# A change to a kernel

A Trainium2 kernel in Tile for eight cores. Each change is traced through the code before it is run; then its result is given, and at the end why.

## The inputs

From the reference program:

~~~python
D_MODEL = 1024
BATCH = 1
SEQ = 1024
DEPTH = 1
HEAD_DIM = 64
MIX_WIDTH = D_MODEL
ATTN_WIDTH = MIX_WIDTH // 2
FOURIER_WIDTH = MIX_WIDTH - ATTN_WIDTH
N_FOURIER_GROUPS = FOURIER_WIDTH // HEAD_DIM
N_Q_HEADS = ATTN_WIDTH // HEAD_DIM
Q_PER_KV = 4
N_KV_HEADS = N_Q_HEADS // Q_PER_KV
KV_WIDTH = N_KV_HEADS * HEAD_DIM
IN_PROJ_WIDTH = FOURIER_WIDTH + ATTN_WIDTH + 2 * KV_WIDTH
WINDOW = 128
BLOCK = 128
N_BUCKETS = 32
MAX_DISTANCE = 128
N_EXPERTS = 16
CAPACITY_FACTOR = 2
D_EXPERT = 1024
N_ADA = 6
EPS = 1e-6
kernel_name = "hybrid_fourier_window_gqa_ec_moe_block"
_drawn_inputs = setup_float32
def setup_float32(seed: int = 0) -> dict:
    key = jax.random.key(0)
    ks = jax.random.split(key, 18)
    f32 = jnp.float32
    nrm = lambda k, shape, s: jax.random.normal(k, shape, f32) * s
    L, D = DEPTH, D_MODEL
    return {
        "x": nrm(ks[0], (BATCH, SEQ, D), 1.0),
        "c": nrm(ks[1], (BATCH, D), 1.0),
        "rel_bias": nrm(ks[2], (N_BUCKETS, N_Q_HEADS), 0.5),
        "w_ada": nrm(ks[3], (L, D, N_ADA * D), 0.5 * D ** -0.5),
        "b_ada": nrm(ks[4], (L, N_ADA * D), 0.02),
        "norm_mix_g": 1.0 + nrm(ks[5], (L, D), 0.02),
        "norm_ffn_g": 1.0 + nrm(ks[6], (L, D), 0.02),
        "w_in": nrm(ks[7], (L, D, IN_PROJ_WIDTH), D ** -0.5),
        "w_fourier": nrm(ks[8], (L, N_FOURIER_GROUPS, HEAD_DIM, HEAD_DIM), HEAD_DIM ** -0.5),
        "b_fourier": nrm(ks[9], (L, N_FOURIER_GROUPS, HEAD_DIM), 0.02),
        "q_norm_g": 1.0 + nrm(ks[10], (L, HEAD_DIM), 0.02),
        "k_norm_g": 1.0 + nrm(ks[11], (L, HEAD_DIM), 0.02),
        "sink": nrm(ks[12], (L, N_Q_HEADS), 1.0),
        "w_out": nrm(ks[13], (L, MIX_WIDTH, D), MIX_WIDTH ** -0.5),
        "w_router": nrm(ks[14], (L, D, N_EXPERTS), D ** -0.5),
        "w_gate": nrm(ks[15], (L, N_EXPERTS, D, D_EXPERT), D ** -0.5),
        "w_up": nrm(ks[16], (L, N_EXPERTS, D, D_EXPERT), D ** -0.5),
        "w_down": nrm(ks[17], (L, N_EXPERTS, D_EXPERT, D), D_EXPERT ** -0.5),
    }
def setup_float32(seed=0):
    import zlib
    import numpy as np
    out = dict(_drawn_inputs(seed))
    spreads = {}
    factors = {'rel_bias': 4.848,
     'b_ada': 3.583,
     'norm_mix_g': 8.0,
     'norm_ffn_g': 8.0,
     'b_fourier': 8.0,
     'q_norm_g': 8.0,
     'k_norm_g': 8.0,
     'sink': 8.0}
    for name, (base, spread) in spreads.items():
        noise = np.random.default_rng([zlib.crc32(name.encode()), seed]).standard_normal(out[name].shape)
        drawn = base * np.exp(spread * noise) if base else spread * noise
        out[name] = __import__('jax').numpy.asarray(drawn.astype(out[name].dtype))
    for name, factor in factors.items():
        out[name] = (out[name] * factor).astype(out[name].dtype)
    return out
def setup_inputs():
    return {k: jnp.asarray(v).astype(jnp.bfloat16) for k, v in setup_float32(0).items()}
~~~

## The kernel

This version passes the check below. Parts that the changes do not touch are left out, as marked.

~~~python
import numpy as np
from concourse import bass, mybir
A = mybir.AluOpType
AF = mybir.ActivationFunctionType
AX = mybir.AxisListType
BF = mybir.dt.bfloat16
F16 = mybir.dt.float16
F32 = mybir.dt.float32
ALL8 = ("core_a", "core_b", "hbm")
NEG = -1e30
EPS = 1e-6
SYNC = mybir.DependencyInfo(mybir.DependencyClass.Sync, mybir.DependencyReason.DATA)
I32 = mybir.dt.int32
GROUP = [list(range(8))]
def input_shard_spec():
    return {
        "w_ada": (None, None, ALL8),
        "b_ada": (None, ALL8),
        "w_gate": (None, ALL8, None, None),
        "w_up": (None, ALL8, None, None),
        "w_down": (None, ALL8, None, None),
    }
# ... lines 23 to 51 left out
def kernel(tc, ins, outs):
# ... lines 53 to 59 left out
    scr = nc.dram_tensor("bias_rows", [8, 512], BF)
    V, S, G, T, Y = nc.vector, nc.scalar, nc.gpsimd, nc.tensor, nc.sync
    def after(later, earlier):
        tc.add_manual_dep(later.ins, earlier.ins.name, SYNC, reason="keep the DMA engines free for an exchange")
        return later
    order = tc.manual_schedule(engines={mybir.EngineType.PE, mybir.EngineType.SP, mybir.EngineType.DVE, mybir.EngineType.Activation, mybir.EngineType.Pool})
    with tc.sbuf_pool(name="keep", bufs=1) as keep, tc.psum_pool(name="ps", bufs=4) as pp, \
            tc.psum_pool(name="pt", bufs=2) as ptt, tc.psum_pool(name="ph", bufs=2) as phh, order:
        def bank(dt=F32):
            return pp.tile([128, 512 if dt == F32 else 1024], dt, name="ps")
        def tbank(dt=F32):
            return ptt.tile([128, 512 if dt == F32 else 1024], dt, name="pt")
        def hbank(dt=F32):
            return phh.tile([128, 512 if dt == F32 else 1024], dt, name="ph")
        wg = [keep.tile([128, 8, 1024], BF, name=f"wg{e}") for e in range(2)]
        wu = [keep.tile([128, 8, 1024], BF, name="wu0"), None]
        xn_all = [keep.tile([128, 8, 256], F16, name=f"xn_all{c}") for c in range(4)]
        x1 = keep.tile([128, 1024], F32, name="x1")
        g2b = keep.tile([128, 1024], F32, name="g2b")
        aff_r = keep.tile([128, 8, 3], F32, name="aff_r")
        mod_all = keep.tile([128, 8, 6], F32, name="mod_all")
        u_all = keep.tile([128, 8, 512], F16, name="u_all")
        G2 = keep.tile([128, 8], F32, name="G2")
        mod16 = keep.tile([128, 48], F16, name="mod16")
        id16 = keep.tile([128, 128], F16, name="id16")
        idbf = keep.tile([128, 128], BF, name="idbf")
        id32 = keep.tile([128, 128], F32, name="id32")
        flip = keep.tile([128, 128], BF, name="flip")
        iota = keep.tile([128, 128], F16, name="iota")
        pidx = keep.tile([128, 1], F32, name="pidx")
        eps = keep.tile([128, 1], F32, name="eps")
        ones16 = keep.tile([128, 8], F16, name="ones16")
        half16 = keep.tile([128, 1], F16, name="half16")
        code = keep.tile([128, 8, 2], I32, name="code")
        mod = mod_all[:].rearrange("p r j -> p (r j)")
        def diag_like(t, pattern_step, base, op, cm):
            V.memset(t[:], 1.0)
            G.affine_select(out=t[:], in_=t[:], compare_op=op, fill=0.0, base=base,
                            pattern=[[pattern_step, 128]], channel_multiplier=cm)
        one_cm = tc.sbuf_pool(name="one", bufs=1)
        rot_cm = tc.sbuf_pool(name="rot", bufs=3)
        with tc.collective(replica_groups=GROUP, shared_outs=[mod_all[:], u_all[:], aff_r[:]] + [t[:] for t in xn_all], sems=7) as cc, \
                one_cm as one, rot_cm as rot:
            c8 = one.tile([128, 8], BF, name="c8")
            S.dma_start(out=c8[:], in_=ins["c"][0].rearrange("(p k) -> p k", p=128))
            wada = one.tile([128, 8, 768], BF, name="wada")
# ... lines 106 to 110 left out
            bada = one.tile([1, 768], BF, name="bada")
            S.dma_start(out=bada[:], in_=ins["b_ada"][:, :])
            rb = one.tile([33, 8], BF, name="rb")
            V.memset(rb[32:33], NEG)
            S.dma_start(out=rb[0:32], in_=ins["rel_bias"][:, :])
            oh = one.tile([33, 512], F16, name="oh")
            S.dma_start(out=oh[:], in_=oh_d[:, :])
            xt = one.tile([128, 3, 1024], BF, name="xt")
# ... lines 119 to 122 left out
            small = one.tile([32, 128], BF, name="small")
            V.memset(small[:], 0.0)
            brow = one.tile([8, 512], BF, name="brow")
# ... lines 126 to 140 left out
            def rsqrt(dst, src, scale):
                S.activation(out=dst, in_=src, func=AF.Ln, scale=scale, bias=eps[:])
                S.activation(out=dst, in_=dst, func=AF.Exp, scale=-0.5)
            ce = one.tile([128, 8], F32, name="ce")
# ... lines 145 to 148 left out
            ca = one.tile([128, 8], F16, name="ca")
# ... lines 150 to 154 left out
            mps = hbank()
            def modulate(ks):
                for k in ks:
                    for j in range(6):
                        T.matmul(mps[:, j:j + 1], lhsT=wada[:, k, j * 128:j * 128 + 128], rhs=ca[:, k:k + 1],
                                 start=(k == 0 and j == 0), stop=False, skip_group_check=True)
            modulate(range(4))
            xss = one.tile([128, 3], F32, name="xss")
            xrs = one.tile([128, 3], F32, name="xrs")
            dg = one.tile([128, 3, 128], F16, name="dg")
            xnT = one.tile([128, 8, 384], F16, name="xnT")
            hT = one.tile([128, 8, 384], F16, name="hT")
            def norm(t):
                junk = rot.tile([128, 1024], BF, name="junk")
                if t:
                    S.activation(out=junk[:], in_=xt[:, t], func=AF.Square, accum_out=xss[:, t:t + 1])
                else:
                    V.scalar_tensor_tensor(out=junk[:], in0=xt[:, t], scalar=1.0, in1=xt[:, t], op0=A.mult, op1=A.mult, accum_out=xss[:, t:t + 1])
            def factor(t):
                rsqrt(xrs[:, t:t + 1], xss[:, t:t + 1], 1.0 / 1024)
                V.tensor_scalar(out=dg[:, t], in0=id16[:], scalar1=xrs[:, t:t + 1], scalar2=None, op0=A.mult)
            def turn_x(t):
                for half in range(2):
                    tps = bank()
                    for i in range(4):
                        d = half * 4 + i
                        T.matmul(tps[:, i * 128:(i + 1) * 128], lhsT=xt[:, t, d * 128:(d + 1) * 128], rhs=dg[:, t], start=True, stop=True)
                    dst = xnT[:, half * 4:half * 4 + 4, t * 128:(t + 1) * 128]
                    if half == 0:
                        V.tensor_copy(dst, tps[:].rearrange("p (a b) -> p a b", a=4))
                    else:
                        S.copy(dst, tps[:].rearrange("p (a b) -> p a b", a=4))
# ... lines 187 to 197 left out
            mod_me = one.tile([128, 6], F32, name="mod_me")
# ... lines 199 to 202 left out
            win = one.tile([128, 8, 1280], BF, name="win")
            w_in = ins["w_in"][0].rearrange("(k p) e -> p k e", p=128)
            dc = one.tile([128, 256], F16, name="dc")
            Y.dma_start(out=dc[:], in_=dc_d[:, :])
            wf = one.tile([128, 4, 128], BF, name="wf")
            V.memset(wf[:], 0.0)
# ... lines 209 to 214 left out
            bias = one.tile([128, 8, 384], BF, name="bias")
            Y.dma_start(out=bias[:], in_=bass.AP(scr[:, :].tensor, 0, [[1, 128], [512, 8], [1, 384]]))
            sink = one.tile([128, 8], BF, name="sink")
            Y.dma_start(out=sink[:], in_=ins["sink"][0].partition_broadcast(128))
            edge = one.tile([128, 2], F32, name="edge")
            Y.dma_start(out=edge[:], in_=edge_d[bass.ds(pid, 1), :].to_broadcast([128, 2]))
            Y.dma_start(out=win[:, :, 0:512], in_=w_in[:, :, 0:512])
            wr = one.tile([128, 8, 16], BF, name="wr")
            Y.dma_start(out=wr[:], in_=ins["w_router"][0].rearrange("(k p) e -> p k e", p=128))
            cs = one.tile([128, 8, 256], F16, name="cs")
# ... lines 225 to 227 left out
            vec = one.tile([128, 32], F32, name="vec")
            V.tensor_copy(vec[:], sps[:, 0:32])
            qk_g = one.tile([128, 1], F32, name="qk_g")
            V.scalar_tensor_tensor(out=qk_g[:], in0=vec[:, 20:21], scalar=0.125, in1=vec[:, 21:22], op0=A.mult, op1=A.mult)
            ab = one.tile([128, 4, 256], F16, name="ab")
# ... lines 233 to 238 left out
            G1 = one.tile([128, 8], F32, name="G1")
# ... lines 240 to 247 left out
            v_sb = one.tile([128, 3, 128], F16, name="v_sb")
            kT = one.tile([128, 384], F16, name="kT")
            kss = one.tile([128, 14], F32, name="kss")
            kn = one.tile([128, 3, 128], F16, name="kn")
# ... lines 252 to 257 left out
            sqk = one.tile([128, 3, 128], F32, name="sqk")
            sqq = one.tile([128, 512], F32, name="sqq")
            u_me = one.tile([128, 512], F16, name="u_me")
# ... lines 261 to 270 left out
            for d in range(8):
                T.matmul(qps[:], lhsT=hT[:, d, 128:256], rhs=win[:, d, 512:1024], start=(d == 0), stop=(d == 7))
            ktp = tbank(F16)
            for t in range(3):
                T.transpose(ktp[:, t * 128:(t + 1) * 128], kn[:, t], id16[:])
            S.copy(kT[:], ktp[:, 0:384])
# ... lines 277 to 281 left out
            qpair = one.tile([128, 4, 2, 64], F16, name="qpair")
# ... lines 283 to 285 left out
            for b, n in ((0, 2), (1, 1)):
                S.copy(v_sb[:, 2 * b:2 * b + n], ksrc[b][:, 0:n, 128:256])
            inc = cc.remote_dma_broadcast_einops(u_all[:], u_me[:], remote_sem=cc.sems[1], repeat="R p c -> S p R c")
            cc.wait_inc(cc.sems[1], inc, acquire=[u_all[:]])
            wout = one.tile([128, 8, 1024], BF, name="wout")
# ... lines 291 to 296 left out
            qT = one.tile([128, 4, 128], F16, name="qT")
# ... lines 298 to 301 left out
            mx = one.tile([128, 8], F32, name="mx")
            nm = one.tile([128, 8], F32, name="nm")
            den = one.tile([128, 8], F32, name="den")
            yps = hbank()
            prs, lpss = {}, {}
            yT = one.tile([128, 8, 128], F16, name="yT")
            cu = one.tile([128, 4, 256], F16, name="cu")
            gates = {}
            def spread(h):
                lpss[h] = bank()
                T.matmul(lpss[h][:, 0:384], lhsT=flip[:], rhs=bias[:, h], start=True, stop=False)
            def logits(h):
                kv, i = h // 4, h % 4
                lo = slice(64 * kv, 64 * kv + 64)
                lps = lpss.pop(h)
                T.matmul(lps[:, 0:384], lhsT=qT[lo, i], rhs=kT[lo, :], start=False, stop=True)
                gates[h] = V.tensor_reduce(out=mx[:, h:h + 1], in_=lps[:, 0:384], op=A.max, axis=AX.X)
                V.tensor_scalar(out=nm[:, h:h + 1], in0=mx[:, h:h + 1], scalar1=sink[:, h:h + 1], scalar2=-1.0, op0=A.max, op1=A.mult)
                prs[h] = rot.tile([128, 384], F16, name="pr", bufs=5)
                S.activation(out=prs[h][:], in_=lps[:, 0:384], func=AF.Exp, bias=nm[:, h:h + 1], accum_out=den[:, h:h + 1])
            def weigh(h):
                kv = h // 4
                lo = slice(64 * kv, 64 * kv + 64)
                ptp = tbank(F16)
                for t in range(3):
                    T.transpose(ptp[:, t * 128:(t + 1) * 128], prs[h][:, t * 128:(t + 1) * 128], id16[:])
                pT = rot.tile([128, 384], F16, name="pT", bufs=4)
                if h % 2:
                    S.copy(pT[:], ptp[:, 0:384])
                else:
                    V.tensor_copy(pT[:], ptp[:, 0:384])
                return pT, lo
            def mix(h, pT, lo):
                for t in range(3):
                    T.matmul(yps[:, h * 64:(h + 1) * 64], lhsT=pT[:, t * 128:(t + 1) * 128], rhs=v_sb[:, t, lo], start=(t == 0), stop=(t == 2))
            dbanks = {}
            def fourier(ct):
                if ct % 2 == 0:
                    dbanks[ct // 2] = hbank()
                dps = dbanks[ct // 2][:, (ct % 2) * 256:(ct % 2) * 256 + 256]
                for r in range(8):
                    T.matmul(dps, lhsT=u_all[:, r, ct * 128:(ct + 1) * 128], rhs=cs[:, r], start=(r == 0), stop=(r == 7))
                if ct % 2:
                    S.copy(cu[:, ct - 1:ct + 1], dbanks[ct // 2][:].rearrange("p (a b) -> p a b", a=2))
            held = {}
            for h in range(2):
                spread(h)
            for h in range(13):
# ... lines 350 to 353 left out
                if 0 <= h - 3 < 8:
# ... lines 355 to 359 left out
            g1b = one.tile([128, 1024], F32, name="g1b")
            def across(dst, base, copy):
                for half in range(2):
                    gps = bank()
                    for i in range(4):
                        col = base + half * 4 + i
                        T.matmul(gps[:, i * 128:(i + 1) * 128], lhsT=mod16[:, col:col + 1].to_broadcast([128, 128]), rhs=id16[:], start=True, stop=True)
                    copy(dst[:, half * 512:(half + 1) * 512], gps[:])
            across(g1b, 16, S.copy)
            wrs = one.tile([128, 8, 16], F16, name="wrs")
            V.tensor_tensor(out=wrs[:], in0=wr[:], in1=G2[:].unsqueeze(2).to_broadcast([128, 8, 16]), op=A.mult)
            bps2 = tbank()
            for d in range(8):
                T.matmul(bps2[:, 0:16], lhsT=mod16[:, 24 + d:25 + d].to_broadcast([128, 128]), rhs=wr[:, d], start=(d == 0), stop=(d == 7))
            rbase = one.tile([128, 16], F32, name="rbase")
            V.tensor_copy(rbase[:], bps2[:, 0:16])
            sk = one.tile([128, 8], F32, name="sk")
            V.tensor_tensor(out=sk[:], in0=sink[:], in1=nm[:], op=A.add)
            S.activation(out=sk[:], in_=sk[:], func=AF.Exp)
            V.tensor_tensor(out=den[:], in0=den[:], in1=sk[:], op=A.add)
            V.reciprocal(den[:], den[:])
            ya = one.tile([128, 512], F16, name="ya")
# ... lines 382 to 389 left out
            ytp = tbank(F16)
            for i in range(4):
                T.transpose(ytp[:, i * 128:(i + 1) * 128], ya[:, i * 128:(i + 1) * 128], id16[:])
            S.copy(yT[:, 4:8], ytp[:, 0:512].rearrange("p (i q) -> p i q", i=4))
            xss2 = one.tile([128, 4], F32, name="xss2")
            x1h = one.tile([128, 1024], F16, name="x1h")
            xtp = tbank(F16)
            xn2T = one.tile([128, 1024], F16, name="xn2T")
            rps = hbank()
            def send(c):
                inc = cc.remote_dma_broadcast_einops(xn_all[c][:], x1h[:, c * 256:(c + 1) * 256], remote_sem=cc.sems[3 + c], repeat="R p c -> S p R c")
                cc.wait_inc(cc.sems[3 + c], inc, acquire=[xn_all[c][:]])
            def turn(c):
                for d in (2 * c, 2 * c + 1):
                    T.transpose(xtp[:, d * 128:(d + 1) * 128], x1h[:, d * 128:(d + 1) * 128], id16[:])
                if c % 2:
                    sl = slice((c - 1) * 256, (c + 1) * 256)
                    V.tensor_copy(xn2T[:, sl], xtp[:, sl])
            for c in range(4):
                sl = slice(c * 256, c * 256 + 256)
                ops = bank()
                for ct in (0, 1, 2, 3, 4, 5, 6, 7):
                    T.matmul(ops[:, 0:256], lhsT=yT[:, ct], rhs=wout[:, ct, sl], start=(ct == 0), stop=(ct == 7))
# ... lines 413 to 415 left out
                junk = rot.tile([128, 1024], BF, name="junk")
# ... lines 417 to 424 left out
            ss2 = one.tile([128, 1], F32, name="ss2")
            eps2 = one.tile([128, 1], F32, name="eps2")
# ... lines 427 to 430 left out
            rmx = one.tile([128, 1], F32, name="rmx")
            rsum = one.tile([128, 1], F32, name="rsum")
            lg = one.tile([128, 16], F32, name="lg")
            aff = one.tile([128, 16], F32, name="aff")
            pay = one.tile([128, 8, 3], F32, name="pay")
# ... lines 436 to 440 left out
            V.reciprocal(rsum[:], rsum[:])
# ... lines 442 to 446 left out
        with tc.sbuf_pool(name="two", bufs=1, reuse_waits="tile") as two, tc.sbuf_pool(name="rot2", bufs=3, reuse_waits="tile") as rot2:
            masks = [two.tile([128, 1024], F16, name=f"mask{i}") for i in range(8)]
            key = two.tile([128, 8, 2], F32, name="key")
            key1 = two.tile([128, 8, 2], F32, name="key1")
# ... lines 451 to 453 left out
            rinv = two.tile([128, 8], F32, name="rinv")
            wt = two.tile([128, 8, 2], F16, name="wt")
            V.reciprocal(rinv[:], aff_r[:, :, 2])
            V.tensor_tensor(out=wt[:], in0=aff_r[:, :, 0:2], in1=rinv[:].unsqueeze(2).to_broadcast([128, 8, 2]), op=A.mult)
            arow = [two.tile([128, 1024], F32, name=f"arow{e}") for e in range(2)]
            aps = []
            for e in range(2):
                for half in range(2):
                    aps.append(bank())
                    for i in range(4):
                        R = half * 4 + i
                        T.transpose(aps[-1][:, i * 128:(i + 1) * 128], key1[:, R, e:e + 1].to_broadcast([128, 128]), id32[:])
            def fill(e):
                V.tensor_copy(arow[e][:, 0:512], aps[2 * e][:])
                S.copy(arow[e][:, 512:1024], aps[2 * e + 1][:])
            wd = [two.tile([128, 8, 1024], BF, name=f"wd{e}") for e in range(2)]
            wu[1] = two.tile([128, 8, 1024], BF, name="wu1")
# ... lines 471 to 474 left out
            widths = (256, 256, 256, 128, 128)
            cols = [slice(sum(widths[:c]), sum(widths[:c + 1])) for c in range(5)]
# ... lines 477 to 481 left out
            first = True
            def count(lhs, col, weight):
                nonlocal first
                T.matmul(rkp[:, col:col + 1], lhsT=lhs, rhs=weight, start=first, stop=False, skip_group_check=True)
                first = False
            warm = tbank()
            def keep_warm():
                T.matmul(warm[:], lhsT=idbf[:], rhs=idbf[:].unsqueeze(1).to_broadcast([128, 4, 128]), start=True, stop=True)
# ... lines 490 to 496 left out
            for e, R in tiles:
# ... lines 498 to 505 left out
                    (V if w == "V" else G).tensor_scalar(out=m[:], in0=arow[e][:], scalar1=key[:, R, e:e + 1], scalar2=None, op0=A.is_lt)
                for J in range(8):
                    count(m[:, J * 128:(J + 1) * 128], e * 8 + J, half16[:] if w == "S" else ones16[:, 0:1])
                keep_warm()
            rank = two.tile([128, 2, 8], F32, name="rank")
            for e in range(2):
                V.tensor_scalar(out=rank[:, e], in0=rkp[:, e * 8:e * 8 + 8], scalar1=64.0 * split[e].count("S"), scalar2=None, op0=A.add)
            pick = two.tile([128, 8, 2, 128], F16, name="pick")
# ... lines 514 to 516 left out
            xT = two.tile([128, 8, 256], F16, name="xT")
            gbank = [bank() for _ in range(4)]
            def gather(J, d):
                T.matmul(gbank[d // 2][:, (d % 2) * 256:(d % 2) * 256 + 256], lhsT=xn_all[d // 2][:, J, (d % 2) * 128:(d % 2) * 128 + 128],
                         rhs=pick[:, J].rearrange("p e s -> p (e s)"), start=(J == 0 and d % 2 == 0), stop=(J == 7), skip_group_check=True)
# ... lines 522 to 534 left out
            wps = hbank()
# ... lines 536 to 538 left out
            wsl = two.tile([128, 2], F32, name="wsl")
            V.tensor_copy(wsl[:], wps[:, 0:2])
            act = [two.tile([128, 8, 128], BF, name=f"act{e}") for e in range(2)]
            def project(w, e, half):
                ps = bank()
                for i in range(4):
                    f = half * 4 + i
                    for d in range(8):
                        T.matmul(ps[:, i * 128:(i + 1) * 128], lhsT=w[e][:, d, f * 128:(f + 1) * 128], rhs=xT[:, d, e * 128:(e + 1) * 128], start=(d == 0), stop=(d == 7))
                return ps
            pT = [two.tile([128, 1024], BF, name=f"pickT{e}") for e in range(2)]
            for e in range(2):
                sgs = []
                for half in range(2):
                    gp = project(wg, e, half)
                    sg = rot2.tile([128, 512], F32, name="sg")
                    S.activation(out=sg[:], in_=gp[:], func=AF.Silu)
                    sgs.append(sg)
                for half in range(2):
                    rps2 = tbank()
                    for i in range(4):
                        J = half * 4 + i
                        T.transpose(rps2[:, i * 128:(i + 1) * 128], rank[:, e, J:J + 1].to_broadcast([128, 128]), id32[:])
                    sl = slice(half * 512, half * 512 + 512)
                    V.tensor_scalar(out=pT[e][:, sl], in0=rps2[:], scalar1=pidx[:], scalar2=None, op0=A.is_equal)
# ... lines 564 to 566 left out
            across(g2b, 40, S.copy)
            n_c = len(cols)
            recv_t = keep.tile([128, 8192], BF, name="wg0")
            out_t = keep.tile([128, 8192], BF, name="wu0")
            recvs = [recv_t[:, 8 * sl.start:8 * sl.stop].rearrange("p (r c) -> p r c", r=8) for sl in cols]
            out_all = [out_t[:, 8 * sl.start:8 * sl.stop].rearrange("p (r c) -> p r c", r=8) for sl in cols]
            with tc.collective(replica_groups=GROUP, shared_outs=recvs + out_all, sems=2 * n_c) as cc:
                def down(c):
                    sl, w = cols[c], widths[c]
                    yp = bank()
                    ysb = rot2.tile([128, 2, 256], BF, name="ysb")
                    for e in range(2):
                        for f in range(8):
                            T.matmul(yp[:, e * w:(e + 1) * w], lhsT=act[e][:, f], rhs=wd[e][:, f, sl], start=(f == 0), stop=(f == 7))
                    S.activation(out=ysb[:, 0, 0:w], in_=yp[:, 0:w], func=AF.Copy, scale=wsl[:, 0:1])
                    V.tensor_scalar(out=ysb[:, 1, 0:w], in0=yp[:, w:2 * w], scalar1=wsl[:, 1:2], scalar2=None, op0=A.mult)
                    part = two.tile([128, 8, w], BF, name=f"part{c}")
                    per = 512 // w
                    for jj in range(8 // per):
                        pps = bank() if jj % 2 else tbank()
                        for k in range(per):
                            J = jj * per + k
                            for e in range(2):
                                T.matmul(pps[:, k * w:(k + 1) * w], lhsT=pT[e][:, J * 128:(J + 1) * 128], rhs=ysb[:, e, 0:w], start=(e == 0), stop=(e == 1))
                        dst = part[:, per * jj:per * jj + per].rearrange("p a b -> p (a b)")
                        if jj % 4 == 1:
                            V.tensor_copy(dst, pps[:])
                        else:
                            S.copy(dst, pps[:])
                    inc = cc.remote_dma_broadcast_einops(recvs[c], part[:], remote_sem=cc.sems[c], rearrange="R p S c -> S p R c")
                    cc.wait_inc(cc.sems[c], inc, acquire=[recvs[c]])
                def finish(c, on_pe):
                    sl, w = cols[c], widths[c]
                    tmp = rot2.tile([128, 256], F32, name="tmp")
                    fin = rot2.tile([128, 256], BF, name="fin")
                    if on_pe:
                        fps = hbank()
                        for R in range(8):
                            T.matmul(fps[:, 0:w], lhsT=idbf[:], rhs=recvs[c][:, R], start=(R == 0), stop=(R == 7))
                        total = fps[:, 0:w]
                    else:
                        half = rot2.tile([128, 4, 256], F32, name="half", bufs=1)
                        V.tensor_tensor(out=half[:, :, 0:w], in0=recvs[c][:, 0:4], in1=recvs[c][:, 4:8], op=A.add)
                        V.tensor_tensor(out=half[:, 0:2, 0:w], in0=half[:, 0:2, 0:w], in1=half[:, 2:4, 0:w], op=A.add)
                        V.tensor_tensor(out=half[:, 0, 0:w], in0=half[:, 0, 0:w], in1=half[:, 1, 0:w], op=A.add)
                        total = half[:, 0, 0:w]
                    V.tensor_tensor(out=tmp[:, 0:w], in0=total, in1=g2b[:, sl], op=A.mult)
                    V.tensor_tensor(out=fin[:, 0:w], in0=tmp[:, 0:w], in1=x1[:, sl], op=A.add)
                    inc = cc.remote_dma_broadcast_einops(out_all[c], fin[:, 0:w], remote_sem=cc.sems[n_c + c], repeat="R p c -> S p R c")
                    cc.wait_inc(cc.sems[n_c + c], inc, acquire=[out_all[c]])
                    Y.dma_start(out=out[0].rearrange("(r p) c -> p r c", p=128)[:, :, sl], in_=out_all[c])
                down(0)
                down(1)
                finish(0, False)
                down(2)
                finish(1, False)
                down(3)
                finish(2, False)
                down(4)
                finish(3, True)
                finish(4, True)
~~~

## The check

Each version is built for the chip and then run in the instruction-level simulator with its race detector on. The run must end, and the outputs must be finite and agree with the reference within bounds. A version can fail by a data race, a semaphore race, a deadlock, NaN or inf, wrong values, a read of memory that it has not written, or a refusal by the build. The simulator fills memory that was never written with NaN and refuses most reads of bytes that still belong to an earlier tile. Tile gives a tile its slot at its first write; tiles of one tag take their slots in the order in which the code first writes them, while other ready work may be reordered; a deadlock over slots is found when the kernel is built. The race detector takes semaphore waits and drains, with what follows from them, as order. Queue order serves between TensorE's matmuls and transposes, except in the row-tile case below; on another engine it does not order a compute instruction's write after an earlier compute instruction's read, whatever the distance. It also counts as data races, when nothing orders them, two engines on one PSUM bank and 32-partition quadrant, reads included; two matmuls from different row tiles of one tiling mode into one bank and quadrant; and two Pool instructions in which different Q7 cores both read or both write the same 16 partitions, the cores being counted from each operand's start partition. A wait on an engine's compute instruction covers its earlier compute instructions. Most reads of SBUF or PSUM bytes last written under another tensor's name are refused, padding included.

## Change 1, to the kernel above

~~~diff
--- before.py
+++ after.py
@@ -138,6 +138,10 @@
             G.dma_start(out=small[16:20], in_=ins["b_fourier"][0].rearrange("(k g) d -> k (g d)", g=2))
             for row, name in ((20, "q_norm_g"), (21, "k_norm_g")):
                 G.dma_start(out=small[row:row + 1].rearrange("o (h c) -> o h c", h=2), in_=ins[name][:, :].unsqueeze(1).to_broadcast([1, 2, 64]))
+            wf = one.tile([128, 4, 128], BF, name="wf")
+            V.memset(wf[:], 0.0)
+            def keep_warm(where, n=512):
+                T.matmul(where[:, 0:n], lhsT=idbf[:], rhs=idbf[:].unsqueeze(1).to_broadcast([128, 4, 128])[:, 0:n // 128], start=True, stop=True)
             def rsqrt(dst, src, scale):
                 S.activation(out=dst, in_=src, func=AF.Ln, scale=scale, bias=eps[:])
                 S.activation(out=dst, in_=dst, func=AF.Exp, scale=-0.5)
@@ -204,16 +208,14 @@
             w_in = ins["w_in"][0].rearrange("(k p) e -> p k e", p=128)
             dc = one.tile([128, 256], F16, name="dc")
             Y.dma_start(out=dc[:], in_=dc_d[:, :])
-            wf = one.tile([128, 4, 128], BF, name="wf")
-            V.memset(wf[:], 0.0)
             for h in range(2):
                 Y.dma_start(out=wf[64 * h:64 * h + 64, :, 64 * h:64 * h + 64],
                             in_=ins["w_fourier"][0].rearrange("(k g) c d -> g c k d", g=2)[h])
             Y.dma_start(out=win[:, :, 1024:1280], in_=w_in[:, :, 1024:1280])
             Y.dma_start(out=win[:, 0:4, 512:1024], in_=w_in[:, 0:4, 512:1024])
             after(Y.dma_start(out=win[:, 4:8, 512:1024], in_=w_in[:, 4:8, 512:1024]), gate1)
-            bias = one.tile([128, 8, 384], BF, name="bias")
-            Y.dma_start(out=bias[:], in_=bass.AP(scr[:, :].tensor, 0, [[1, 128], [512, 8], [1, 384]]))
+            bias = one.tile([128, 8, 386], BF, name="bias")
+            Y.dma_start(out=bias[:, :, 0:384], in_=bass.AP(scr[:, :].tensor, 0, [[1, 128], [512, 8], [1, 384]]))
             sink = one.tile([128, 8], BF, name="sink")
             Y.dma_start(out=sink[:], in_=ins["sink"][0].partition_broadcast(128))
             edge = one.tile([128, 2], F32, name="edge")
@@ -236,6 +238,9 @@
                     T.matmul(fps[:, c * 256:c * 256 + 128], lhsT=dc[:, 0:128], rhs=wf[:, ct + c], start=True, stop=True)
                     T.matmul(fps[:, c * 256 + 128:c * 256 + 256], lhsT=dc[:, 128:256], rhs=wf[:, ct + c], start=True, stop=True)
                 V.tensor_copy(ab[:, ct:ct + 2].rearrange("p a b -> p (a b)"), fps[:])
+            wps0 = tbank()
+            for _ in range(6):
+                keep_warm(wps0)
             G1 = one.tile([128, 8], F32, name="G1")
             V.scalar_tensor_tensor(out=G1[:], in0=mod[:, 8:16], scalar=1.0, in1=vec[:, 0:8], op0=A.add, op1=A.mult)
             for d in range(8):
@@ -246,7 +251,7 @@
             V.scalar_tensor_tensor(out=G2[:], in0=mod[:, 32:40], scalar=1.0, in1=vec[:, 8:16], op0=A.add, op1=A.mult)
             V.tensor_copy(mod16[:], mod)
             v_sb = one.tile([128, 3, 128], F16, name="v_sb")
-            kT = one.tile([128, 384], F16, name="kT")
+            kT = one.tile([128, 386], F16, name="kT")
             kss = one.tile([128, 14], F32, name="kss")
             kn = one.tile([128, 3, 128], F16, name="kn")
             kbank = [bank(), bank()]
@@ -268,12 +273,16 @@
                                 in1=kss[:, 4 * b:4 * b + 2 * n].rearrange("p (t h) -> p t h", t=n).unsqueeze(3).to_broadcast([128, n, 2, 64]), op=A.mult)
             V.tensor_scalar(out=bias[:, :, 0:128], in0=bias[:, :, 0:128], scalar1=edge[:, 0:1], scalar2=None, op0=A.add)
             V.tensor_scalar(out=bias[:, :, 256:384], in0=bias[:, :, 256:384], scalar1=edge[:, 1:2], scalar2=None, op0=A.add)
+            V.tensor_copy(bias[:, :, 384:386], sink[:].unsqueeze(2).to_broadcast([128, 8, 2]))
+            V.memset(kT[:, 384:386], 0.0)
             for d in range(8):
                 T.matmul(qps[:], lhsT=hT[:, d, 128:256], rhs=win[:, d, 512:1024], start=(d == 0), stop=(d == 7))
+            for b, n in ((0, 2), (1, 1)):
+                S.copy(v_sb[:, 2 * b:2 * b + n], ksrc[b][:, 0:n, 128:256])
             ktp = tbank(F16)
             for t in range(3):
                 T.transpose(ktp[:, t * 128:(t + 1) * 128], kn[:, t], id16[:])
-            S.copy(kT[:], ktp[:, 0:384])
+            S.copy(kT[:, 0:384], ktp[:, 0:384])
             S.square(sqq[:], qps[:])
             V.tensor_reduce(out=kss[:, 6:14], in_=sqq[:].rearrange("p (h c) -> p h c", h=8), op=A.add, axis=AX.X)
             rsqrt(kss[:, 6:14], kss[:, 6:14], 1.0 / 64)
@@ -283,8 +292,6 @@
             V.tensor_tensor(out=qpair[:].rearrange("p i k c -> p k i c"), in0=qps[:].rearrange("p (k i c) -> p k i c", k=2, i=4),
                             in1=kss[:, 6:14].rearrange("p (k i) -> p k i", k=2).unsqueeze(3).to_broadcast([128, 2, 4, 64]), op=A.mult)
             gate2 = S.copy(u_me[:], ups[:])
-            for b, n in ((0, 2), (1, 1)):
-                S.copy(v_sb[:, 2 * b:2 * b + n], ksrc[b][:, 0:n, 128:256])
             inc = cc.remote_dma_broadcast_einops(u_all[:], u_me[:], remote_sem=cc.sems[1], repeat="R p c -> S p R c")
             cc.wait_inc(cc.sems[1], inc, acquire=[u_all[:]])
             wout = one.tile([128, 8, 1024], BF, name="wout")
@@ -299,26 +306,23 @@
             for i in range(4):
                 T.transpose(qtp[:, i * 128:(i + 1) * 128], qpair[:, i].rearrange("p k c -> p (k c)"), id16[:])
             V.tensor_scalar(out=qT[:], in0=qtp[:, 0:512].rearrange("p (i q) -> p i q", i=4), scalar1=qk_g[:], scalar2=None, op0=A.mult)
-            mx = one.tile([128, 8], F32, name="mx")
             nm = one.tile([128, 8], F32, name="nm")
             den = one.tile([128, 8], F32, name="den")
             yps = hbank()
             prs, lpss = {}, {}
             yT = one.tile([128, 8, 128], F16, name="yT")
             cu = one.tile([128, 4, 256], F16, name="cu")
-            gates = {}
             def spread(h):
                 lpss[h] = bank()
-                T.matmul(lpss[h][:, 0:384], lhsT=flip[:], rhs=bias[:, h], start=True, stop=False)
+                T.matmul(lpss[h][:, 0:386], lhsT=flip[:], rhs=bias[:, h], start=True, stop=False)
             def logits(h):
                 kv, i = h // 4, h % 4
                 lo = slice(64 * kv, 64 * kv + 64)
                 lps = lpss.pop(h)
-                T.matmul(lps[:, 0:384], lhsT=qT[lo, i], rhs=kT[lo, :], start=False, stop=True)
-                gates[h] = V.tensor_reduce(out=mx[:, h:h + 1], in_=lps[:, 0:384], op=A.max, axis=AX.X)
-                V.tensor_scalar(out=nm[:, h:h + 1], in0=mx[:, h:h + 1], scalar1=sink[:, h:h + 1], scalar2=-1.0, op0=A.max, op1=A.mult)
-                prs[h] = rot.tile([128, 384], F16, name="pr", bufs=5)
-                S.activation(out=prs[h][:], in_=lps[:, 0:384], func=AF.Exp, bias=nm[:, h:h + 1], accum_out=den[:, h:h + 1])
+                T.matmul(lps[:, 0:386], lhsT=qT[lo, i], rhs=kT[lo, :], start=False, stop=True)
+                V.tensor_reduce(out=nm[:, h:h + 1], in_=lps[:, 0:385], op=A.max, axis=AX.X, negate=True)
+                prs[h] = rot.tile([128, 386], F16, name="pr", bufs=5)
+                S.activation(out=prs[h][:, 0:385], in_=lps[:, 0:385], func=AF.Exp, bias=nm[:, h:h + 1], accum_out=den[:, h:h + 1])
             def weigh(h):
                 kv = h // 4
                 lo = slice(64 * kv, 64 * kv + 64)
@@ -343,6 +347,14 @@
                     T.matmul(dps, lhsT=u_all[:, r, ct * 128:(ct + 1) * 128], rhs=cs[:, r], start=(r == 0), stop=(r == 7))
                 if ct % 2:
                     S.copy(cu[:, ct - 1:ct + 1], dbanks[ct // 2][:].rearrange("p (a b) -> p a b", a=2))
+            g1b = one.tile([128, 1024], F32, name="g1b")
+            rbase = one.tile([128, 16], F32, name="rbase")
+            wrs = one.tile([128, 8, 16], F16, name="wrs")
+            def across(dst, base, half, where, copy):
+                for i in range(4):
+                    col = base + half * 4 + i
+                    T.matmul(where[:, i * 128:(i + 1) * 128], lhsT=mod16[:, col:col + 1].to_broadcast([128, 128]), rhs=id16[:], start=True, stop=True)
+                copy(dst[:, half * 512:(half + 1) * 512], where[:])
             held = {}
             for h in range(2):
                 spread(h)
@@ -351,32 +363,19 @@
                     logits(h)
                 if h + 2 < 8:
                     spread(h + 2)
+                if h in (1, 3):
+                    across(g1b, 16, h // 2, hbank(), S.copy)
+                if h == 5:
+                    bps2 = hbank()
+                    for d in range(8):
+                        T.matmul(bps2[:, 0:16], lhsT=mod16[:, 24 + d:25 + d].to_broadcast([128, 128]), rhs=wr[:, d], start=(d == 0), stop=(d == 7))
+                    V.tensor_copy(rbase[:], bps2[:, 0:16])
                 if 0 <= h - 3 < 8:
                     held[h - 3] = weigh(h - 3)
                 if 0 <= h - 5 < 8:
                     mix(h - 5, *held[h - 5])
                 if h in (6, 7, 8, 9):
                     fourier(h - 6)
-            g1b = one.tile([128, 1024], F32, name="g1b")
-            def across(dst, base, copy):
-                for half in range(2):
-                    gps = bank()
-                    for i in range(4):
-                        col = base + half * 4 + i
-                        T.matmul(gps[:, i * 128:(i + 1) * 128], lhsT=mod16[:, col:col + 1].to_broadcast([128, 128]), rhs=id16[:], start=True, stop=True)
-                    copy(dst[:, half * 512:(half + 1) * 512], gps[:])
-            across(g1b, 16, S.copy)
-            wrs = one.tile([128, 8, 16], F16, name="wrs")
-            V.tensor_tensor(out=wrs[:], in0=wr[:], in1=G2[:].unsqueeze(2).to_broadcast([128, 8, 16]), op=A.mult)
-            bps2 = tbank()
-            for d in range(8):
-                T.matmul(bps2[:, 0:16], lhsT=mod16[:, 24 + d:25 + d].to_broadcast([128, 128]), rhs=wr[:, d], start=(d == 0), stop=(d == 7))
-            rbase = one.tile([128, 16], F32, name="rbase")
-            V.tensor_copy(rbase[:], bps2[:, 0:16])
-            sk = one.tile([128, 8], F32, name="sk")
-            V.tensor_tensor(out=sk[:], in0=sink[:], in1=nm[:], op=A.add)
-            S.activation(out=sk[:], in_=sk[:], func=AF.Exp)
-            V.tensor_tensor(out=den[:], in0=den[:], in1=sk[:], op=A.add)
             V.reciprocal(den[:], den[:])
             ya = one.tile([128, 512], F16, name="ya")
             V.tensor_tensor(out=ya[:].rearrange("p (h c) -> p h c", h=8), in0=yps[:].rearrange("p (h c) -> p h c", h=8),
@@ -387,10 +386,7 @@
                 T.matmul(yfp, lhsT=ab[:, ct, 0:128], rhs=cu[:, ct, 0:128], start=True, stop=False)
                 T.matmul(yfp, lhsT=ab[:, ct, 128:256], rhs=cu[:, ct, 128:256], start=False, stop=True)
             V.tensor_tensor(out=yT[:, 0:4], in0=fps[:].rearrange("p (a b) -> p a b", a=4), in1=vec[:, 16:20].unsqueeze(2).to_broadcast([128, 4, 128]), op=A.add)
-            ytp = tbank(F16)
-            for i in range(4):
-                T.transpose(ytp[:, i * 128:(i + 1) * 128], ya[:, i * 128:(i + 1) * 128], id16[:])
-            S.copy(yT[:, 4:8], ytp[:, 0:512].rearrange("p (i q) -> p i q", i=4))
+            V.tensor_tensor(out=wrs[:], in0=wr[:], in1=G2[:].unsqueeze(2).to_broadcast([128, 8, 16]), op=A.mult)
             xss2 = one.tile([128, 4], F32, name="xss2")
             x1h = one.tile([128, 1024], F16, name="x1h")
             xtp = tbank(F16)
@@ -405,11 +401,19 @@
                 if c % 2:
                     sl = slice((c - 1) * 256, (c + 1) * 256)
                     V.tensor_copy(xn2T[:, sl], xtp[:, sl])
+            opss = [bank() for _ in range(4)]
+            for c in range(4):
+                for ct in range(4):
+                    T.matmul(opss[c][:, 0:256], lhsT=yT[:, ct], rhs=wout[:, ct, c * 256:c * 256 + 256], start=(ct == 0), stop=False)
+            ytp = tbank(F16)
+            for i in range(4):
+                T.transpose(ytp[:, i * 128:(i + 1) * 128], ya[:, i * 128:(i + 1) * 128], id16[:])
+            S.copy(yT[:, 4:8], ytp[:, 0:512].rearrange("p (i q) -> p i q", i=4))
             for c in range(4):
                 sl = slice(c * 256, c * 256 + 256)
-                ops = bank()
-                for ct in (0, 1, 2, 3, 4, 5, 6, 7):
-                    T.matmul(ops[:, 0:256], lhsT=yT[:, ct], rhs=wout[:, ct, sl], start=(ct == 0), stop=(ct == 7))
+                ops = opss[c]
+                for ct in (4, 5, 6, 7):
+                    T.matmul(ops[:, 0:256], lhsT=yT[:, ct], rhs=wout[:, ct, sl], start=False, stop=(ct == 7))
                 V.tensor_tensor(out=x1[:, sl], in0=ops[:, 0:256], in1=g1b[:, sl], op=A.mult)
                 V.tensor_tensor(out=x1[:, sl], in0=x1[:, sl], in1=xt[:, 1, sl], op=A.add)
                 S.activation(out=x1h[:, sl], in_=x1[:, sl], func=AF.Copy, scale=xrs[:, 1:2])
@@ -422,6 +426,7 @@
             turn(3)
             for d in range(8):
                 T.matmul(rps[:, 0:16], lhsT=xn2T[:, d * 128:(d + 1) * 128], rhs=wrs[:, d], start=(d == 0), stop=(d == 7))
+            g2ps = [bank(), bank()]
             ss2 = one.tile([128, 1], F32, name="ss2")
             eps2 = one.tile([128, 1], F32, name="eps2")
             V.scalar_tensor_tensor(out=eps2[:], in0=xrs[:, 1:2], scalar=EPS, in1=xrs[:, 1:2], op0=A.mult, op1=A.mult)
@@ -438,6 +443,8 @@
             V.tensor_reduce(out=rmx[:], in_=lg[:], op=A.max, axis=AX.X)
             V.tensor_scalar(out=rmx[:], in0=rmx[:], scalar1=-1.0, scalar2=None, op0=A.mult)
             S.activation(out=aff[:], in_=lg[:], func=AF.Exp, bias=rmx[:], accum_out=rsum[:])
+            for half in range(2):
+                across(g2b, 40, half, g2ps[half], S.copy)
             V.reciprocal(rsum[:], rsum[:])
             V.tensor_scalar(out=pay[:, :, 0:2], in0=aff[:].rearrange("p (s e) -> p s e", s=8), scalar1=rsum[:], scalar2=2.0 ** -27, op0=A.mult, op1=A.max)
             inc = cc.remote_dma_broadcast_einops(aff_r[:], pay[:], remote_sem=cc.sems[2], rearrange="R p S e -> S p R e")
@@ -472,8 +479,8 @@
                 src = ins[name][0, e].rearrange("(k p) f -> p k f", p=128)
                 for q in range(4):
                     after(Y.dma_start(out=w[e][:, 2 * q:2 * q + 2], in_=src[:, 2 * q:2 * q + 2]), gate3)
-            widths = (256, 256, 256, 128, 128)
-            cols = [slice(sum(widths[:c]), sum(widths[:c + 1])) for c in range(5)]
+            widths = (256, 256, 256, 256)
+            cols = [slice(sum(widths[:c]), sum(widths[:c + 1])) for c in range(4)]
             for sl in cols:
                 for e in range(2):
                     src = ins["w_down"][0, e].rearrange("(k p) f -> p k f", p=128)
@@ -485,8 +492,6 @@
                 T.matmul(rkp[:, col:col + 1], lhsT=lhs, rhs=weight, start=first, stop=False, skip_group_check=True)
                 first = False
             warm = tbank()
-            def keep_warm():
-                T.matmul(warm[:], lhsT=idbf[:], rhs=idbf[:].unsqueeze(1).to_broadcast([128, 4, 128]), start=True, stop=True)
             split = (["V", "S", "V", "S", "V", "V", "S", "V"], ["V", "S", "V", "P", "V", "S", "V", "S"])
             tiles = [(e, R) for e in range(2) for R in range(8)]
             turns = {"V": 0, "S": 0, "P": 0}
@@ -494,7 +499,7 @@
             depth = {"V": 3, "S": 3, "P": 2}
             made = []
             fill(0)
-            for e, R in tiles:
+            for n, (e, R) in enumerate(tiles):
                 if (e, R) == (0, 2):
                     fill(1)
                 w = split[e][R]
@@ -506,7 +511,8 @@
                     (V if w == "V" else G).tensor_scalar(out=m[:], in0=arow[e][:], scalar1=key[:, R, e:e + 1], scalar2=None, op0=A.is_lt)
                 for J in range(8):
                     count(m[:, J * 128:(J + 1) * 128], e * 8 + J, half16[:] if w == "S" else ones16[:, 0:1])
-                keep_warm()
+                if n >= 8:
+                    keep_warm(warm)
             rank = two.tile([128, 2, 8], F32, name="rank")
             for e in range(2):
                 V.tensor_scalar(out=rank[:, e], in0=rkp[:, e * 8:e * 8 + 8], scalar1=64.0 * split[e].count("S"), scalar2=None, op0=A.add)
@@ -532,6 +538,11 @@
                         S.activation(out=xT[:, d], in_=src, func=AF.Identity, scale=G2[:, d:d + 1], bias=mod[:, 24 + d:25 + d])
                     else:
                         V.tensor_scalar(out=xT[:, d], in0=src, scalar1=G2[:, d:d + 1], scalar2=mod[:, 24 + d:25 + d], op0=A.mult, op1=A.add)
+            ptp = []
+            for e in range(2):
+                ptp.append(tbank(F16))
+                for J in range(8):
+                    T.transpose(ptp[e][:, J * 128:(J + 1) * 128], pick[:, J, e], id16[:])
             wps = hbank()
             for e in range(2):
                 for J in range(8):
@@ -554,32 +565,28 @@
                     sg = rot2.tile([128, 512], F32, name="sg")
                     S.activation(out=sg[:], in_=gp[:], func=AF.Silu)
                     sgs.append(sg)
-                for half in range(2):
-                    rps2 = tbank()
-                    for i in range(4):
-                        J = half * 4 + i
-                        T.transpose(rps2[:, i * 128:(i + 1) * 128], rank[:, e, J:J + 1].to_broadcast([128, 128]), id32[:])
-                    sl = slice(half * 512, half * 512 + 512)
-                    V.tensor_scalar(out=pT[e][:, sl], in0=rps2[:], scalar1=pidx[:], scalar2=None, op0=A.is_equal)
+                V.tensor_single_scalar(out=pT[e][:], in_=ptp[e][:], scalar=0.0, op=A.is_gt)
                 for half in range(2):
                     up = project(wu, e, half)
                     V.tensor_tensor(out=act[e][:, half * 4:half * 4 + 4].rearrange("p a b -> p (a b)"), in0=sgs[half][:], in1=up[:], op=A.mult)
-            across(g2b, 40, S.copy)
             n_c = len(cols)
             recv_t = keep.tile([128, 8192], BF, name="wg0")
             out_t = keep.tile([128, 8192], BF, name="wu0")
             recvs = [recv_t[:, 8 * sl.start:8 * sl.stop].rearrange("p (r c) -> p r c", r=8) for sl in cols]
             out_all = [out_t[:, 8 * sl.start:8 * sl.stop].rearrange("p (r c) -> p r c", r=8) for sl in cols]
             with tc.collective(replica_groups=GROUP, shared_outs=recvs + out_all, sems=2 * n_c) as cc:
+                ysbs = {}
                 def down(c):
                     sl, w = cols[c], widths[c]
-                    yp = bank()
-                    ysb = rot2.tile([128, 2, 256], BF, name="ysb")
+                    yp = hbank()
+                    ysbs[c] = rot2.tile([128, 2, 256], BF, name="ysb", bufs=3)
                     for e in range(2):
                         for f in range(8):
                             T.matmul(yp[:, e * w:(e + 1) * w], lhsT=act[e][:, f], rhs=wd[e][:, f, sl], start=(f == 0), stop=(f == 7))
-                    S.activation(out=ysb[:, 0, 0:w], in_=yp[:, 0:w], func=AF.Copy, scale=wsl[:, 0:1])
-                    V.tensor_scalar(out=ysb[:, 1, 0:w], in0=yp[:, w:2 * w], scalar1=wsl[:, 1:2], scalar2=None, op0=A.mult)
+                    for e in range(2):
+                        S.activation(out=ysbs[c][:, e, 0:w], in_=yp[:, e * w:(e + 1) * w], func=AF.Copy, scale=wsl[:, e:e + 1])
+                def scatter(c):
+                    sl, w = cols[c], widths[c]
                     part = two.tile([128, 8, w], BF, name=f"part{c}")
                     per = 512 // w
                     for jj in range(8 // per):
@@ -587,9 +594,9 @@
                         for k in range(per):
                             J = jj * per + k
                             for e in range(2):
-                                T.matmul(pps[:, k * w:(k + 1) * w], lhsT=pT[e][:, J * 128:(J + 1) * 128], rhs=ysb[:, e, 0:w], start=(e == 0), stop=(e == 1))
+                                T.matmul(pps[:, k * w:(k + 1) * w], lhsT=pT[e][:, J * 128:(J + 1) * 128], rhs=ysbs[c][:, e, 0:w], start=(e == 0), stop=(e == 1))
                         dst = part[:, per * jj:per * jj + per].rearrange("p a b -> p (a b)")
-                        if jj % 4 == 1:
+                        if jj % 4 == 1 or c == n_c - 1 and jj % 2:
                             V.tensor_copy(dst, pps[:])
                         else:
                             S.copy(dst, pps[:])
@@ -617,11 +624,13 @@
                     Y.dma_start(out=out[0].rearrange("(r p) c -> p r c", p=128)[:, :, sl], in_=out_all[c])
                 down(0)
                 down(1)
+                scatter(0)
+                down(2)
+                scatter(1)
                 finish(0, False)
-                down(2)
+                down(3)
+                scatter(2)
                 finish(1, False)
-                down(3)
+                scatter(3)
                 finish(2, False)
-                down(4)
                 finish(3, True)
-                finish(4, True)
~~~

### Trace

1. Hunks in order.
 - `wf` and its memset move up; `keep_warm(where, n)` is defined early.
 - `bias` goes to [128, 8, 386]; its DMA targets columns 0:384.
 - `wps0 = tbank()` receives six dummy matmuls.
 - `kT` goes to 386 columns. New: a V copy of `sink` into `bias[:, :, 384:386]` and a memset of `kT[:, 384:386]`. The `v_sb` copies move up.
 - `mx`, `gates`, `sk` go. Logits are 386 wide; the max uses `negate=True` over 385; exp runs over 385.
 - `g1b`, `rbase` and `wrs` are declared earlier; `across` takes a half and a bank; the head loop uses `hbank()` at h = 1, 3, 5.
 - The out projection is split over `opss`, four `ps` banks; `ytp` follows the first half.
 - `g2ps` takes two `ps` banks, and `across(g2b…)` moves before the affinity exchange.
 - Widths become four times 256; `keep_warm(warm)` runs from n = 8.
 - `ptp`: two `pt` banks with transposes of `pick`; `pT` is built by `is_gt`.
 - `down` is split into `down` and `scatter`, with `yp = hbank()` and a new tail order.

2. `wf`: `V.memset(wf[:], 0.0)` still precedes the Y DMAs writing its diagonal blocks, so the zero blocks are written under that name and Tile orders the overlap. It closes.

3. Sink column. Who writes `bias[:, h]`, now read as 386 columns by `spread`? The DMA writes 0:384 and `V.tensor_copy(bias[:, :, 384:386], …)` writes the last two. `sink[:].unsqueeze(2).to_broadcast([128, 8, 2])` matches the target shape. `kT[lo, :]` gets 0:384 from S and 384:386 from the memset. Every byte read is written. The flip matmul reorders partitions, and the sink is equal on all of them, so column 384 becomes sink[h] plus a product with zeros. 386 fp32 are 1544 bytes, within one 2 KiB bank.

4. Softmax arithmetic. Formerly nm = -max(mx, sink), and den gained exp(sink + nm). Now column 384 joins both the max and `accum_out`, so den already holds that term; removal of `sk` matches. `prs[h]` is written over 0:385, while `weigh` reads three blocks up to 384, so column 385 is never read. Does `negate=True` negate the result or the input? The Trainium skill does not say; the author's use as the exp bias needs the result negated. A negated input would let masked entries dominate. This remains a small uncertainty. `gates` has no reader in the printed lines; left-out lines cannot be checked.

5. `wps0`. `idbf` is filled in lines left out, and is read by the later keep-warm in the passing version. Each matmul is 512 fp32, one bank, `start=True`. The tile has only PE accesses, so its slot can be released once they finish; no reader is needed.

6. Moved `v_sb` copies. They read `ksrc` banks after the K/V matmuls. V also reads those banks for `kn`; Tile serializes same-bank accesses of two engines, and V's reads come first in the code before and after the change, so moving S earlier leaves that order as it was. `mix` still follows the writes.

7. `ph` slots in the head loop, two available. First writes run: g1b half 0 (h = 1), half 1 (h = 3), `bps2` (h = 5), then `yps` by `mix(0)` later in that same trip, then the Fourier banks at h = 6 and h = 8. Could `yps` plus these deadlock? Half 0 takes A, half 1 B; `bps2` takes A after the first S.copy; `yps` takes B after the second S.copy, issued at h = 3; the first Fourier bank takes A after the `rbase` copy; the second takes A after the S.copy at h = 7. Each release is by an instruction issued earlier and independent of the waiter, so no cycle. `mod16`, `id16` and `wr` were written before. `rot` tag `pr` with five slots: logits(5) needs `prs[0]`, read by weigh(0) at h = 3. It closes; at h = 7, `prs[2]` was read at h = 5.

8. `opss`: four `ps` banks, all held. First writes wait for lps banks, freed by the exps, and for a `fps` bank if that comes from `ps`, freed by the V add producing `yT[:, 0:4]`, which is issued before. No other `ps` tile is first written until `g2ps`, after V has read every `ops`. Within each bank: ct 0 has start=True, ct 1 to 7 have none. Trip c = 0 opens bank 0, trips 1 to 3 open others, then ct 4 resumes bank 0. The Trainium skill (PSUM) gives `first_mm` a zero region of one bank and the written quadrants, so the other banks' starts do not clear bank 0's bits. `yT[:, 4:8]` is written by S before ct 4 to 7. `wrs` is written by V before the router matmuls.

9. `g2ps`: matmuls cover 512 columns each, then S.copy fills half of `g2b`; both halves are written, long before `finish`. The four `aps` banks follow once these are released.

10. `ptp`: each tile is 1024 F16, exactly 2 KiB. `pick[:, J, e]` is [128, 128], same dtype as `id16`. The Trainium skill warns that 2-byte transposes write pairs; here runs are 128 elements at unit step from even starts, so every pair is an aligned word. Both `pt` slots are then held until `V.tensor_single_scalar` for e = 0 and 1. No other `pt` tile is first written in between: `project` uses `bank()`, `wps` is an `hbank`, and `rps2` is gone. The first later one is in scatter(0), after both reads. VectorE may read F16 PSUM. Is `pT` the same matrix? It was rank == slot index, tokens along the free axis; `pick` is the gather's selector, with its producer left out, and weights enter separately through `wt` and `wsl`. Its transpose above zero gives the same 0/1 entries.

11. Tail. `yp` holds two groups at columns 0:256 and 256:512; group e = 1 starts after e = 0 finished, so clearing bits costs nothing. `ysb` has three slots: down(3) needs the one of down(0), whose reader scatter(0) was issued earlier. `ph` slots cycle through S reads. `part` stays 4 × 4096 bytes, as 3 × 4096 plus 2 × 2048 before. Semaphores are 2 × 4 = 8: 0 to 3 for receives, 4 to 7 for outputs. Cross-core: V in scatter(2) follows finish(0), which needs all cores' scatter(0), earlier in every program. scatter(3) follows finish(1), needing scatter(1). No cycle appears. `recvs` spans 4 × 2048 = 8192 columns, the whole tile. In scatter(3), jj = 1 and 3 go to V, disjoint slices of `part`.

12. Space: `bias`, `kT` and five `pr` slots grow by tens of bytes each while `mx` and `sk` go; no total can be formed.

13. Weighing: slots, accumulation groups and write coverage all close. The riskiest new access is the 386-column `kT`/`bias` read, closed by `V.memset(kT[:, 384:386], 0.0)` and the sink copy. Residual doubt lies in `negate=True` and left-out uses of removed names. The forecast is that the version passes.

Verdict before the run: it passes the check (chance of passing: 80 in 100).

### Result

The version passed the check.

## Why change 1 passed

A near version read memory that it had not written, or went out of bounds:

~~~text
concourse.bass_interp.WorkerFailure: Worker process crashed during simulation: 1 (exit code 1), 2 (exit code 1), 3 (exit code 1), 4 (exit code 1), 5 (exit code 1), 6 (exit code 1), 7 (exit code 1), 8 (exit code 1)
Worker 1 raised RuntimeError: Attempt to read data for sbuf tensor bias_320 (id: 52) accessed memory that's partially uninitialized
(The other workers' errors are in this exception's `raised`, and on stderr.)
~~~

From that version to this one:

~~~diff
--- before.py
+++ after.py
@@ -274,5 +274,5 @@
             V.tensor_scalar(out=bias[:, :, 0:128], in0=bias[:, :, 0:128], scalar1=edge[:, 0:1], scalar2=None, op0=A.add)
             V.tensor_scalar(out=bias[:, :, 256:384], in0=bias[:, :, 256:384], scalar1=edge[:, 1:2], scalar2=None, op0=A.add)
-            V.tensor_copy(bias[:, :, 384], sink[:])
+            V.tensor_copy(bias[:, :, 384:386], sink[:].unsqueeze(2).to_broadcast([128, 8, 2]))
             V.memset(kT[:, 384:386], 0.0)
             for d in range(8):
~~~

The easiest place to break was the widening of the logits from 384 to 386 columns. `spread` takes `rhs=bias[:, h]`, all 386 columns of a head, while the DMA fills only `bias[:, :, 0:384]`. The remaining two come from `V.tensor_copy(bias[:, :, 384:386], sink[:].unsqueeze(2).to_broadcast([128, 8, 2]))`. In the second matmul, in `logits`, the operand is `kT[lo, :]`: `S.copy(kT[:, 0:384], …)` leaves two columns, written by `V.memset(kT[:, 384:386], 0.0)`. So every byte both matmuls read has a writer under its own name.

The near version differs only in that copy: `V.tensor_copy(bias[:, :, 384], sink[:])` writes one column per head, so column 385 of each of the eight heads has no writer. Its run stopped on "sbuf tensor bias_320 … partially uninitialized". The message does not name the reader; it is likely the flip matmul in `spread`, the printed read that covers column 385. The deciding rule, from the check's statement and this message, is that an operand of a plain matmul (not a transpose) may not include unwritten bytes, even where their product is unused: `tensor_reduce` and the exp read `lps[:, 0:385]`, and `weigh` reads only `prs` columns below 384.

The sink then enters the maximum and `accum_out` once, through column 384, which replaces the removed `sk` term.

On a chip. No chip run of this version is shown, and a pass in the simulator leaves that open.

The trace in hindsight. The forecast was right. Step 3 decided it: it counted 386 columns read, 0:384 from the DMA and the last two from the sink copy, and step 13 named that read as the riskiest. One statement is false. Step 11: "`ph` slots cycle through S reads"; S reads the four `yp` banks, but `wps` is read by `V.tensor_copy(wsl[:], wps[:, 0:2])` and the `fps` of `finish(3, True)` by V. The slot conclusion stands. The pass settles step 4's doubt over `negate=True` and shows that no left-out line uses a removed name in a way that fails. Step 10's meaning of `pick` and the condition around step 7's `logits` call rested on left-out lines.

To carry over. When an operand is widened by padding columns, count the columns the matmul reads against the columns each writer fills, on every widened operand, including a column whose result nobody uses.
